# A change to a kernel

A Trainium2 kernel in raw Bass. Each change is traced through the code before it is run; then its result is given, and at the end why.

## The inputs

From the reference program:

~~~python
D_MODEL = 1024
BATCH = 1
SEQ = 512
DEPTH = 2
HEAD_DIM = 64
N_Q_HEADS = 16
N_KV_HEADS = 4
Q_PER_KV = N_Q_HEADS // N_KV_HEADS
WINDOW = 128
BLOCK = 128
ROPE_THETA = 10000.0
ATTN_Q_W = N_Q_HEADS * HEAD_DIM
ATTN_KV_W = N_KV_HEADS * HEAD_DIM
CONV_DIM = D_MODEL
CONV_WIDTH = 31
IN_COLS = ATTN_Q_W + 2 * ATTN_KV_W + 2 * CONV_DIM + 2 * D_MODEL
N_KEYS = 128
N_EXPERTS = N_KEYS * N_KEYS
N_RET_HEADS = 8
D_KEY = 256
HALF_KEY = D_KEY // 2
TOPK_HALF = 16
TOPK = 16
PEER_CHUNK = 128
EPS = 1e-6
NEG_INF = -1e30
kernel_name = "hybrid_swa_conformer_peer_adaln"
_drawn_inputs = setup_inputs
def setup_inputs(seed: int = 0) -> dict:
    key = jax.random.key(seed)
    ks = jax.random.split(key, 24)
    f32 = jnp.float32
    D = D_MODEL
    def nrm(k, shape, scale):
        return jax.random.normal(k, shape, f32) * scale
    x = jax.random.normal(ks[0], (BATCH, SEQ, D), f32)
    c = jax.random.normal(ks[1], (BATCH, D), f32)
    offset = jax.random.randint(ks[2], (BATCH, 1), 0, 1024, dtype=jnp.int32)
    positions = (jnp.arange(SEQ, dtype=jnp.int32)[None, :] + offset).astype(jnp.int32)
    return {
        "x": x,
        "c": c,
        "positions": positions,
        "ada_w": nrm(ks[3], (DEPTH, D, 6 * D), 0.5 * D ** -0.5),
        "ada_b": nrm(ks[4], (DEPTH, 6 * D), 0.01),
        "norm_mix_g": 1.0 + nrm(ks[5], (DEPTH, D), 0.05),
        "w_in": nrm(ks[6], (DEPTH, D, IN_COLS), D ** -0.5),
        "q_norm_g": 1.0 + nrm(ks[7], (DEPTH, HEAD_DIM), 0.05),
        "k_norm_g": 1.0 + nrm(ks[8], (DEPTH, HEAD_DIM), 0.05),
        "attn_sinks": nrm(ks[9], (DEPTH, N_Q_HEADS), 0.5),
        "w_o_attn": nrm(ks[10], (DEPTH, ATTN_Q_W, D), ATTN_Q_W ** -0.5),
        "conv_w": nrm(ks[11], (DEPTH, CONV_WIDTH, CONV_DIM), CONV_WIDTH ** -0.5),
        "conv_b": nrm(ks[12], (DEPTH, CONV_DIM), 0.01),
        "conv_ln_g": 1.0 + nrm(ks[13], (DEPTH, CONV_DIM), 0.05),
        "conv_ln_b": nrm(ks[14], (DEPTH, CONV_DIM), 0.01),
        "w_o_conv": nrm(ks[15], (DEPTH, CONV_DIM, D), CONV_DIM ** -0.5),
        "w_out": nrm(ks[16], (DEPTH, D, D), D ** -0.5),
        "norm_ffn_g": 1.0 + nrm(ks[17], (DEPTH, D), 0.05),
        "peer_w_query": nrm(ks[18], (DEPTH, D, N_RET_HEADS * D_KEY), D ** -0.5),
        "peer_sub_keys": nrm(ks[19], (DEPTH, N_RET_HEADS, 2, N_KEYS, HALF_KEY), HALF_KEY ** -0.5),
        "peer_u": nrm(ks[20], (DEPTH, N_EXPERTS, D), D ** -0.5),
        "peer_v": nrm(ks[21], (DEPTH, N_EXPERTS, D), 0.5),
    }
def setup_inputs(seed=0):
    import zlib
    import numpy as np
    out = dict(_drawn_inputs(seed))
    spreads = {}
    factors = {'ada_b': 3.225,
     'norm_mix_g': 3.809,
     'q_norm_g': 8.0,
     'k_norm_g': 8.0,
     'attn_sinks': 8.0,
     'conv_b': 8.0,
     'conv_ln_g': 3.986,
     'conv_ln_b': 8.0}
    for name, (base, spread) in spreads.items():
        noise = np.random.default_rng([zlib.crc32(name.encode()), seed]).standard_normal(out[name].shape)
        drawn = base * np.exp(spread * noise) if base else spread * noise
        out[name] = __import__('jax').numpy.asarray(drawn.astype(out[name].dtype))
    for name, factor in factors.items():
        out[name] = (out[name] * factor).astype(out[name].dtype)
    return out
~~~

## The kernel

This version passes the check below. Parts that the changes do not touch are left out, as marked.

~~~python
from contextlib import ExitStack
import numpy as np
import concourse.bass as bass
from concourse import mybir
F32 = mybir.dt.float32
F32R = mybir.dt.float32r
U32 = mybir.dt.uint32
I32 = mybir.dt.int32
ALU = mybir.AluOpType
ACT = mybir.ActivationFunctionType
AX = mybir.AxisListType.X
P = 128
DEPTH, D, T = 2, 1024, 512
C = D // P
HEAD, NKV, R = 64, 4, 4
NB = T // P
TAPS = 31
PAD = TAPS - 1
NKEYS = 128
RH, TOPK = 8, 16
EPS = 1e-6
LOWEST = -3.0e38
EARLY = 2
FIRST_GATES = 4
ND = T - P
NBD = NB - 1
GROUP = 8
GROUPS = ND // GROUP
U_ROUTE = 40
C_FIRST, C_TILES = 43, 75
HALF = 64
HALF_GROUPS = HALF // GROUP
STORED = ND // HALF - 2
NS = STORED * HALF
PARTS = 8
PART = NKEYS // PARTS
# ... lines 37 to 42 stand in the diff
LN_STEPS = 2 * C
PAIRS = ((0, 3, TOPK), (3, TOPK, 4))
CAND = sum((a1 - a0) * b for a0, a1, b in PAIRS)
ROW4 = PAIRS[1][0] * TOPK // 4 - PAIRS[1][0]
DOTS_FIRST, DOTS_BY_GROUP = 4, 114
TOP_STEPS = RH * 45 + NB * 65 + 2
I_K, I_V, I_Q = 2 * EARLY, 2 * EARLY + 2, 2 * EARLY + 4
I_GLU = I_Q + C - 2 * EARLY
I_AG = 28
I_AO = I_AG + FIRST_GATES
I_AP = I_AO + FIRST_GATES
I_CG = 44
I_CP = I_CG + 2 * FIRST_GATES
I_OUT = 60
I_QRY = 68
I_U = 84
# ... lines 59 to 64 stand in the diff
O_LG = O_CB + C
O_LB = O_LG + C
O_QG = O_LB + C
O_KG = O_QG + 1
O_SK = O_KG + 1
O_AB = O_SK + NKV * R
O_UB = O_AB + 6 * C
O_VB = O_UB + 1
PL = O_VB + 1
UNITS = NB * NKV
EARLY_TAPS = (0, 0, 0, 0, 5, 4, 3, 2, 2, 2, 2, 3, 3, 3, 3, 3)
UNIT_TAPS = (7, 7, 7, 6) + (8,) * (UNITS - 4)
GATE_TAPS = 7
ADDED = {5: (1, 2, 3, 4), 6: (5,)}
MIDDLE_LOADS = {54: (0, 1), 56: (2, 3), 58: (4, 5, 6), 60: (7, 8, 9, 10), 62: (11, 12, 13, 14),
                64: (15, 16, 17, 18), 66: (19, 20, 21, 22), 67: (23,), 69: (24, 25, 26), 71: (27,),
                76: (28,), 78: (29,), 80: (30,), 82: (31,)}
MIDDLE_USES = {53: (0, 1, 2), 55: (3, 4, 5, 6), 57: (7, 8, 9, 10), 59: (11, 12, 13, 14),
               60: (15, 16), 61: (17, 18), 62: (19, 20), 63: (21, 22), 64: (23,),
               70: (24,), 72: (25,), 74: (26,), 76: (27,), 78: (28,), 80: (29,), 82: (30,), 84: (31,)}
def gate_tile(c):
    return 2 * c if c < EARLY else I_GLU + 2 * c
def unit(u):
    p, n, half = u // (2 * NB), u // 2 % NB, u % 2
# ... lines 89 to 122 left out
def build_trunk(nc, stream, u_rows, ada, params_d, keys_d, con_d, x_d, c_d, pos_d, c_scr, g_scr, out_d):
    with ExitStack() as ctx:
        region_base = [nc.sbuf_base]
        def at(name, off_kb, shape, dt=F32):
            return nc.alloc_sbuf_tensor_at(name, shape, dt, offset=off_kb)
        def sem(name):
            return ctx.enter_context(nc.semaphore(name))
# ... lines 130 to 139 left out
        h_hi = keep("h_hi", [P, C, T], F32R)
        h_lo_base = cur[0]
        h_lo = keep("h_lo", [P, C, T], F32R)
        raw_base = cur[0]
        raw = keep("raw", [P, 4, C, P])
        w_lo = at("w_lo", raw_base, [P, 4, C, P], F32R)
        w_hi = keep("w_hi", [P, 4, C, P], F32R)
# ... lines 147 to 154 left out
        spare = keep("spare", [P, 32])
# ... lines 156 to 163 left out
        sq_base = cur[0]
# ... lines 165 to 170 left out
        base = cur[0]
        KB = 1024
        assert base + 91 * KB <= nc.sbuf_usable_end, (base, nc.sbuf_usable_end)
        o_hi = at("o_hi", base, [P, C, T], F32R)
        o_lo = at("o_lo", base + 16 * KB, [P, C, T], F32R)
        qT = at("qT", base + 32 * KB, [P, C, T])
        kT = at("kT", base + 48 * KB, [P, 2, P + T])
        vn = at("vn", base + 53 * KB, [P, NB + 1, NKV * HEAD])
        uT = at("uT", base + 58 * KB, [P, C, PAD + T])
        n_hi = at("n_hi", base + 58 * KB, [P, C, T], F32R)
        yT = at("yT", base + 75 * KB, [P, C, T])
        n_lo = at("n_lo", base + 75 * KB, [P, C, T], F32R)
        vT = at("vT", base, [P, 2, T])
        qg = at("qg", base + 8 * KB, [P, 2, T])
        agate = at("agate", base + 58 * KB, [P, FIRST_GATES, T])
        scores_sb = [hs[:].rearrange("p a (b k) -> p (a b) k", b=2), sq[:].rearrange("p a (b k) -> p (a b) k", b=2)]
        pT = hx[:].rearrange("p b (r q) -> p b r q", r=R)
        turns = at("turns", base + 14 * KB, [P, T])
        rows0 = at("rows0", base + 16 * KB, [P, ADA_1, D])
        pos_i = at("pos_i", base + 8 * KB, [P, T], I32)
        ang = at("ang", base + 10 * KB, [P, T])
        turn = at("turn", base + 12 * KB, [P, T])
        cgate = at("cgate", base + 48 * KB, [P, FIRST_GATES, T])
        middle = [qT[:, 0:2].rearrange("p a t -> p (a t)"), cgate[:, 0:2].rearrange("p a t -> p (a t)"),
                  qT[:, 2:4].rearrange("p a t -> p (a t)"), cgate[:, 2:4].rearrange("p a t -> p (a t)")]
        S_ring = at("S_ring", base, [P, 8, NB, NKEYS])
        qk = at("qk", base + 16 * KB, [P, 4, T])
        v16 = at("v16", base + 24 * KB, [P, NB, 2 * RH, TOPK])
        i16 = at("i16", base + 28 * KB, [P, NB, 2 * RH, TOPK], U32)
        eq = at("eq", base + 32 * KB, [P, RH * TOPK, TOPK])
        cand = at("cand", base + 40 * KB, [P, RH, CAND])
        small = base + 48 * KB
        i16f = at("i16f", small, [P, 2 * RH, TOPK])
        t16 = at("t16", small + 1024, [P, RH, TOPK])
        p16 = at("p16", small + 1536, [P, RH, TOPK], U32)
        shifted = at("shifted", small + 2048, [P, 3, RH * TOPK], U32)
        parts = at("parts", small + 3584, [P, 3, RH * TOPK])
        abf = at("abf", small + 5120, [P, 2, RH * TOPK])
        line4 = at("line4", small + 6144, [P, RH * TOPK])
        esum = at("esum", small + 6656, [P, 2, RH])
        row_no = at("row_no", small + 6784, [P, 2, P])
        routed = at("routed", small + 8192, [P, NB, 3, RH * TOPK])
        ijg = at("ijg", base + 64 * KB, [P, 3, ND])
        g_out = at("g_out", base + 68 * KB + 512, [P, 2, ND])
        sparse = base + 71 * KB + 512
        ids_u = at("ids_u", sparse, [P, P], U32)
        ids_v = at("ids_v", sparse + 512, [P, P], U32)
        g_sp = at("g_sp", sparse + 1024, [P, P])
# ... lines 219 to 224 stand in the diff
        coef = at("coef", base + 84 * KB, [P, 2, ND])
        cf_hi = [at(f"cf_hi{k}", base + kb, [P, ND], F32R) for k, kb in
                 enumerate((64 * KB, 64 * KB + 1536, 87 * KB, 88 * KB + 512))]
        cf_lo = [at("cf_lo0", rstd_base, [P, ND], F32R), at("cf_lo1", base + 67 * KB, [P, ND], F32R),
                 at("cf_lo2", h_lo_base + 4928, [P, ND], F32R), at("cf_lo3", h_lo_base + 6464, [P, ND], F32R)]
        y_sp = at("y_sp", h_lo_base, [P, D])
        w_rows = [at(f"w_rows{k}", h_hi_base + 4 * KB * k, [P, D]) for k in range(4)]
        gbuf = at("gbuf", sq_base, [P, SLOTS, D])
        x_squares = at("x_squares", sq_base, [P, C, T])
        h_tok = at("h_tok", h_lo_base, [P, C, T])
        ps = ctx.enter_context(nc.psum_tensor("ps", [P, 8, 512], F32))
        ident = con[:, K_ID:K_ID + P]
        mean = con[:, K_MEAN:K_MEAN + P]
        eps = con[:, K_EPS:K_EPS + 1]
        eps_k = con[:, K_EPSK:K_EPSK + 1]
        eps_q = con[:, K_EPSQ:K_EPSQ + 1]
        iota = con[:, K_IOTA:K_IOTA + P]
# ... lines 242 to 247 stand in the diff
        const_in = sem("const_in")
        rope_in = sem("rope_in")
        c_in = sem("c_in")
        x_in = sem("x_in")
        ada_in = [sem(f"ada_in{s}") for s in range(4)]
        last_rows = sem("last_rows")
        c_silu = sem("c_silu")
        mod_step = sem("mod_step")
        mod_add = sem("mod_add")
        mod_sum = sem("mod_sum")
        rope_step = sem("rope_step")
        rope_sin = sem("rope_sin")
        lay = sem("lay")
        x_upd = sem("x_upd")
        sq_done = sem("sq_done")
        sq_used = sem("sq_used")
        sq_added = sem("sq_added")
        rt_done = sem("rt_done")
        rs_done = sem("rs_done")
        diag_done = sem("diag_done")
        late_gate = sem("late_gate")
        ln_root = sem("ln_root")
        ln_inv = sem("ln_inv")
# ... lines 271 to 314 left out
        mrg_lo = sem("mrg_lo")
        key_in = sem("key_in")
        r_mm = sem("r_mm")
        r_ev = sem("r_ev")
        s_read = sem("s_read")
        top_step = sem("top_step")
        g_exp = sem("g_exp")
        rt_ready = sem("rt_ready")
        rt_tr = sem("rt_tr")
        rt_ev = sem("rt_ev")
        g_st = [sem(f"gelu_stored{s}") for s in range(2)]
        lr_done = sem("lr_done")
        c_mm = sem("c_mm")
        c_ev = sem("c_ev")
        c_st = sem("c_stored")
        cg_in = [sem(f"cg_in{s}") for s in range(4)]
        cg_free = sem("cg_free")
        cf_hid = sem("cf_hid")
        cf_ready = sem("cf_ready")
        out_st = sem("out_st")
        id_r = sem("id_r")
        h_tr = sem("h_tr")
        h_ev = sem("h_ev")
        ids_in = sem("ids_in")
# ... lines 339 to 344 stand in the diff
        y_tr = sem("y_tr")
        v_rows = stream.rearrange("n p c q -> (n p) (c q)")
        block = ctx.enter_context(nc.Block())
        @block.sync
        def _(sp):
            sp.dma_start(pos_i[:], pos_d.broadcast_to([P, T])).then_inc(rope_in, 16)
            sp.dma_start(con[:], con_d).then_inc(rope_in, 16)
            sp.dma_start(cact[:], c_d.broadcast_to([P, D])).then_inc(c_in, 16)
            for n in range(ADA_1):
                if n == 12:
                    sp.dma_start(xT[:], x_d).then_inc(x_in, 16)
                    sp.dma_start(params[:], params_d).then_inc(const_in, 16)
                if n == 14:
                    for i in range(2):
                        sp.dma_start(raw[:, i], stream[i]).then_inc(loaded[i], 16)
                sp.dma_start(rows0[:, n], ada[n]).then_inc(ada_in[n // 4] if n < 14 else last_rows, 16)
            sp.wait_ge(primed, 1)
            with sp.Fori(0, DEPTH) as l:
                def load(s, g):
                    n = sp.snap(g)
                    sp.wait_ge(tile_done, n + 1)
                    sp.dma_start(raw[:, s], stream[n]).then_inc(loaded[s], 16)
                def load_rows(s, g, used):
                    n = sp.snap(g)
# ... lines 369 to 379 left out
                with sp.Fori(1, 52 // 4) as r:
                    for s in range(4):
                        load(s, l * NT + 4 * r + s)
                for i in range(52, I_U):
# ... lines 384 to 386 left out
                with sp.Fori(I_U // 4, (I_U + U_ROUTE) // 4 + 1) as r:
# ... lines 388 to 395 left out
                for u in range(U_ROUTE + 4, NKEYS + 4):
                    load(u % 4, l * NT + I_U + u)
# ... lines 398 to 405 left out
                for j in (4, 5):
                    load_cg(j % 4, j, l * (NKEYS + 4) + j + 1)
                def w_loads(r, k0=0, k1=32, rows=True):
                    for k in range(k0, k1):
                        load(k % 4, l * NT + I_W + 32 * r + k + 4)
                        if 32 * r + k + 6 < NKEYS if k1 < 32 else True:
                            load_cg((k + 2) % 4, 32 * r + k + 6, l * (NKEYS + 4) + 32 * r + k + 7)
                        if rows and k % 8 == 6:
                            n = ADA_ALL + k // 8 + 4
                            load_rows(k // 8, l * ADA_ALL + n + 4 * r, l * ADA_ALL + n - 2 + 4 * r)
                w_loads(0, 0, 1, False)
                for n in range(4):
                    load_rows(n, l * ADA_ALL + ADA_ALL + n, l * ADA_ALL + ADA_ALL + n - 2)
                w_loads(0, 1)
                with sp.Fori(1, 3) as r:
                    w_loads(r)
                w_loads(3, 0, 28, False)
                load(0, l * NT + NT)
                load(1, l * NT + NT + 1)
            for c in range(C):
                sp.wait_ge(x_upd, DEPTH * C + c + 1)
                sp.dma_start(out_d[:, c], xT[:, c]).then_inc(out_st, 16)
            sp.wait_ge(out_st, 16 * C)
# ... lines 429 to 434 stand in the diff
                def low(s, g):
                    high = pool.snap(g + 1)
# ... lines 437 to 450 stand in the diff
                        out=gbuf[:, n % SLOTS], out_offset=None, in_=table,
                        in_offset=bass.IndirectOffsetOnAxis(ap=ids[:, k:k + 1], axis=0)).then_inc(row_in[n % SLOTS], 16)
                for u in range(U_ROUTE):
# ... lines 454 to 460 stand in the diff
                    pool.wait_ge(room, l * (2 * P - SLOTS) + n - SLOTS + 1)
                    pool.wait_ge(row_used, l * 2 * P + n + 1)
                    nc.gpsimd.tensor_tensor(spare[:, 16:17], spare[:, 17:18], spare[:, 18:19], ALU.add).then_inc(room, 1)
                    gather(n)
        @block.tensor
        def _(pe):
            pe.wait_ge(rope_in, 32)
            def token_sums(b, squares, first, last):
                for tt in range(NB):
                    mm = nc.tensor.matmul(ps[:, b, 2 * tt:2 * tt + 2], squares[:, tt * P:(tt + 1) * P],
                                          mean[:, 0:2], start=first and tt == 0, stop=last and tt == NB - 1)
                return mm
            for c in range(C):
                pe.wait_ge(sqx_done, c + 1)
                mm = token_sums(0, x_squares[:, c], c == 0, c == C - 1)
            mm.then_inc(sqx_used, 1)
# ... lines 477 to 490 stand in the diff
                        nc.tensor.matmul(ps[:, b, 0:n], wh, lo[:, c, t0:T], start=False, stop=False)
                        mm = nc.tensor.matmul(ps[:, b, 0:n], wl, hi[:, c, t0:T], start=False, stop=c == C - 1)
                    mm.then_inc(tile_done, 1)
                def first_pair(i, hi, lo, highs, chunks):
                    for q in range(2):
                        pe.wait_ge(bank_read[q], l * (NE // 2) + i // 2 + 1)
                    pe.wait_ge(lo_done, l * NT + i + 6)
                    for c in range(C):
                        pe.wait_ge(highs[0], highs[1] + c + 1)
                        for q in range(2):
                            nc.tensor.matmul(ps[:, q], w_hi[:, (i + q) % 4, c], hi[:, c], start=c == 0, stop=False)
                            nc.tensor.matmul(ps[:, q], w_lo[:, (i + q) % 4, c], hi[:, c], start=False, stop=False)
                        pe.wait_ge(chunks[0], chunks[1] + c + 1)
                        for q in range(2):
                            mm = nc.tensor.matmul(ps[:, q], w_hi[:, (i + q) % 4, c], lo[:, c], start=False, stop=c == C - 1)
# ... lines 506 to 512 stand in the diff
                            product(s, l * NT + 4 * r + s, l * (NE // 2) + 2 * r + s // 2 + 1, hi, lo,
                                    ready if s == 0 else None)
                def spread(b, k):
                    for tt in range(NB):
                        pe.wait_ge(diag_done, NB * k + tt + 1)
                        mm = nc.tensor.matmul(ps[:, b, tt * P:(tt + 1) * P], mean, rstd[:, tt * P:(tt + 1) * P],
                                              start=True, stop=True)
                    mm.then_inc(rs_wide, 1)
                spread(7, 2 * l)
                def feature_sum(k):
                    pe.wait_ge(qsq, l * 10 + k + 1)
                    if k < 2:
                        mm = nc.tensor.matmul(ps[:, 7 - 4 * k], con[:, K_BLK:K_BLK + P], sq[:, k % 2], start=True, stop=True)
                    else:
                        p, r = (k - 2) // R, (k - 2) % R
                        for n in range(NB):
                            col = 2 * NB * R * p + 2 * R * n + 2 * r
                            mm = nc.tensor.matmul(ps[:, 7 - 2 * p, col:col + 2], sq[:, k % 2, n * P:(n + 1) * P],
                                                  con[:, K_BLK:K_BLK + P:HEAD], start=True, stop=True)
                    mm.then_inc(qss, 1)
                def rotate(k):
                    if k < 2:
                        pe.wait_ge(qn, l * 2 + k + 1)
# ... lines 536 to 581 left out
                first_pair(0, h_hi, h_lo, (hhi_done, 2 * l * C), (h_ready, 2 * l * C))
                for i in range(2, I_Q + C):
                    proj(i, h_hi, h_lo)
# ... lines 585 to 605 left out
                for u in range(UNITS):
# ... lines 607 to 609 left out
                    proj(I_Q + C + u, h_hi, h_lo)
                    values(u)
                def pairs(i0, n, hi, lo):
                    with pe.Fori(i0 // 4, i0 // 4 + n // 2) as r:
                        for s in range(4):
                            a, b = (h_hi, h_lo) if s % 2 == 0 else (hi, lo)
                            product(s, l * NT + 4 * r + s, l * (NE // 2) + 2 * r + s // 2 + 1, a, b)
# ... lines 617 to 625 left out
                proj(I_CG, h_hi, h_lo)
                proj(I_CG + 1, h_hi, h_lo)
                for c in range(4, C):
                    channel_sum(c)
                proj(I_CG + 2, h_hi, h_lo)
# ... lines 631 to 636 left out
                proj(I_CG + 3, h_hi, h_lo)
# ... lines 638 to 643 left out
                proj_loop(I_OUT + 4, I_QRY, o_hi, o_lo)
# ... lines 645 to 648 left out
                spread(6, 2 * l + 1)
                def half_scores(hp):
                    if hp == 0:
                        pe.wait_ge(key_in, 16 * l + 16)
                    if hp >= 4:
                        pe.wait_ge(r_ev, l * 16 + hp - 3)
                    pe.wait_ge(bank_read[hp % 2], read_no(I_QRY + hp))
                    for tt in range(NB):
                        mm = nc.tensor.matmul(ps[:, 2 + hp % 4, tt * P:(tt + 1) * P], qk[:, hp % 4, tt * P:(tt + 1) * P],
                                              keys[:, hp], start=True, stop=True)
                    mm.then_inc(r_mm, 1)
                first_pair(I_QRY, h_hi, h_lo, (hhi_done, 2 * l * C + C), (h_ready, 2 * l * C + C))
                half_scores(0)
                for i in range(I_QRY + 2, I_U):
                    proj(i, h_hi, h_lo)
                    half_scores(i - 1 - I_QRY)
                half_scores(I_U - 1 - I_QRY)
                pe.wait_ge(id_r, 1)
                for c in range(C):
                    cols = slice((c % 4) * P, (c % 4 + 1) * P)
                    nc.tensor.matmul(ps[:, 6 + c // 4, cols], h_hi[:, c, 0:P], ident_r[:], start=True, stop=False)
                    mm = nc.tensor.matmul(ps[:, 6 + c // 4, cols], h_lo[:, c, 0:P], ident_r[:], start=False, stop=True)
                mm.then_inc(h_tr, 1)
                def u_tiles(u0, n):
# ... lines 673 to 679 stand in the diff
                    pe.wait_ge(lr_done, l * GROUPS + g + 1)
                    for q in range(2):
                        pe.wait_ge(c_ev, l * 2 * GROUPS + 2 * g + q + 1)
                        for t in range(4):
                            slot = GROUP * (g % 2) + 4 * q + t
# ... lines 685 to 691 stand in the diff
                    if u == U_ROUTE + 2:
                        for tt in range(1, NB):
                            pe.wait_ge(rt_ready, l * NBD + tt)
                            for k in range(3):
                                mm = nc.tensor.transpose(ps[:, 2 + tt, k * P:(k + 1) * P], routed[:, tt, k], ident)
                            mm.then_inc(rt_tr, 1)
                    while g < GROUPS and group_tile(g) == u:
                        c_group(g)
                        g += 1
                W_ORDER = tuple(range(2, C)) + (0, 1)
                def experts(s, j, g, first, last):
                    pe.wait_ge(cf_ready, j + 5)
                    pe.wait_ge(lo_done, g + 5)
                    for c in range(C) if last else W_ORDER:
                        if first and c < 2:
                            pe.wait_ge(bank_read[c], (l + 1) * (NE // 2) + 1)
                        nc.tensor.matmul(ps[:, c, P:T], w_hi[:, s, c], cf_hi[s][:], start=first, stop=False)
                        nc.tensor.matmul(ps[:, c, P:T], w_hi[:, s, c], cf_lo[s][:], start=False, stop=False)
                        mm = nc.tensor.matmul(ps[:, c, P:T], w_lo[:, s, c], cf_hi[s][:], start=False, stop=last)
                        if last:
                            if c == C - 1:
                                mm.then_inc(tile_done, 1)
                            if c == 0:
                                pe.wait_ge(row_used, (l + 1) * 2 * P + 4)
# ... lines 716 to 723 left out
                with pe.Fori(1, NKEYS // 4 - 1) as r:
# ... lines 725 to 737 left out
        def _(act):
            act.wait_ge(c_in, 16)
            nc.scalar.activation(cact[:], cact[:], ACT.Silu).then_inc(c_silu, 1)
            for k, dst in enumerate((sinT, cosT)):
                act.wait_ge(rope_sin, 2 * k + 1)
                nc.scalar.activation(dst[:], turn[:], ACT.Sin).then_inc(rope_sin, 1)
            act.wait_ge(rope_in, 32)
            nc.scalar.copy(ident_r[:], ident).then_inc(id_r, 1)
            def root_table():
                nc.scalar.activation(spare[:, 30:31], eps, ACT.Sqrt)
            def squares_of_x(c):
                nc.scalar.activation(x_squares[:, c], xT[:, c], ACT.Square).then_inc(sqx_done, 1)
            root_table()
            act.wait_ge(x_in, 16)
            for c in range(C):
                squares_of_x(c)
            act.wait_ge(primed, 1)
            for i in range(2):
                act.wait_ge(loaded[i], 16)
                nc.scalar.copy(w_hi[:, i], raw[:, i]).then_inc(hi_done, 1)
            with act.Fori(0, DEPTH) as l:
                def read_no(i):
                    return l * (NE // 2) + i // 2 + 2
                def high(s, g):
                    nc.scalar.copy(w_hi[:, s], raw[:, s]).then_inc(hi_done, 1)
# ... lines 763 to 768 stand in the diff
                def token_root(b):
                    nc.scalar.activation(rs[:], ps[:, b, 0:2 * NB], ACT.Sqrt, scale=1.0 / D ** 2,
                                         bias=eps).then_inc(rt_done, 1)
                def modulated(w):
                    act.wait_ge(lay, 3 * l + w + 2)
                    for c in range(C):
                        n = (2 * l + w) * C + c
                        act.wait_ge(hx_done, n + 1)
                        if c >= 2:
                            act.wait_ge(h_ready, (2 * l + w) * C + c - 1)
                        nc.scalar.activation(hs[:, c % 2], hx[:, c % 2], ACT.Identity, scale=gs[:, w, c:c + 1],
                                             bias=md[:, 3 * w * C + c:3 * w * C + c + 1]).then_inc(hs_done, 1)
                        act.wait_ge(hs_done, n + 1)
                        nc.scalar.copy(h_hi[:, c], hs[:, c % 2]).then_inc(hhi_done, 1)
                act.wait_ge(sqx_used, l + 1)
                token_root(0)
                modulated(0)
                def sigmoid(tile, dst, buffer_read):
                    act.wait_ge(bank_read[1], buffer_read)
                    act.wait_ge(tile_done, l * NT + tile + 5)
                    nc.scalar.activation(dst, ps[:, 0], ACT.Sigmoid).then_inc(bank_read[0], 1)
                def key_root(k):
                    act.wait_ge(qss, l * 10 + k + 1)
                    nc.scalar.activation(hs[:, k], ps[:, 7 - 4 * k], ACT.Sqrt, scale=1.0 / HEAD, bias=eps_k).then_inc(qrt, 1)
# ... lines 793 to 804 left out
                def normalise(u):
                    sc = scores_sb[u % 2][:, :, own(unit(u)[0]):]
                    act.wait_ge(a_den, 3 * (l * UNITS + u) + 3)
                    for r in range(R):
                        ins = nc.scalar.mul(sc[:, r], sc[:, r], st[:, u % 2, 5, r:r + 1])
# ... lines 810 to 815 left out
                for i in range(I_Q + C):
# ... lines 817 to 826 left out
                    else:
# ... lines 828 to 835 left out
                        nc.scalar.mul(qg[:, k % 2], ps[:, b], gain).then_inc(bank_read[b], 1)
# ... lines 837 to 925 left out
                        high_at(I_CG + 2 * m + 3)
                    act.wait_ge(mrg, l * C + m + 1)
                    nc.scalar.copy(o_hi[:, m], hx[:, m % 2]).then_inc(mrg_hi, 1)
                def updated_square(c):
                    act.wait_ge(bank_read[c % 2], read_no(I_OUT + c))
                    nc.scalar.activation(x_squares[:, c], xT[:, c], ACT.Square).then_inc(sq_done, 1)
                ll = act.snap(l + 0)
                root_table()
                for i in range(I_OUT, I_QRY):
                    high_at(i + 2)
                    if i > I_OUT:
                        updated_square(i - 1 - I_OUT)
                    if i == I_OUT + 2:
                        act.wait_ge(tile_done, l * NT + I_OUT + 4)
                        act.dma_start(keys[:], keys_d[ll]).then_inc(key_in, 16)
                updated_square(C - 1)
                act.wait_ge(sq_used, l + 1)
                token_root(7)
                modulated(1)
                def half_scores_in(hp):
                    act.wait_ge(r_mm, l * 16 + hp + 1)
                    if hp >= 8:
                        act.wait_ge(s_read, l * 8 + hp // 2 - 3)
# ... lines 949 to 954 stand in the diff
                        half_scores_in(i - 1 - I_QRY)
                half_scores_in(I_U - 1 - I_QRY)
                act.wait_ge(h_tr, l + 1)
                for k in range(2):
                    nc.scalar.copy(h_tok[:, 4 * k:4 * k + 4, 0:P],
# ... lines 960 to 965 stand in the diff
                    nc.scalar.activation(g_out[:, b], ps[:, b, 0:ND], ACT.Gelu).then_inc(bank_read[b], 1)
                    act.wait_ge(bank_read[b], read_no(I_U + u))
                    act.dma_start(g_scr[u], g_out[:, b]).then_inc(g_st[b], 16)
                u = 0
                for tt in range(NB):
                    while u < EXP_TILES[tt]:
                        u_tile(u)
                        u += 1
                    act.wait_ge(g_exp, 2 * (l * NB + tt) + 1)
                    nc.scalar.activation(t16[:], t16[:], ACT.Exp).then_inc(g_exp, 1)
                while u < U_ROUTE:
                    u_tile(u)
                    u += 1
                g = 0
                while u < NKEYS:
                    u_tile(u)
                    while g < GROUPS and group_tile(g) == u:
                        hb = g // HALF_GROUPS
                        if g % HALF_GROUPS == 0:
                            act.wait_ge(c_st, (l * STORED + max(hb - 1, 0)) * 16 * PARTS + 64)
                        for q in range(2):
                            n, tok = 2 * g + q, (GROUP * g + 4 * q) % HALF
                            act.wait_ge(c_mm, l * 2 * GROUPS + n + 5)
# ... lines 989 to 1004 left out
                with act.Fori(0, NKEYS // 4 - 1) as r:
# ... lines 1006 to 1020 left out
        def _(dve):
            starts = [(bank_read[0], 1), (bank_read[1], 1), (g_st[0], 16), (g_st[1], 16), (tile_done, 4),
                      (c_mm, 4), (c_ev, 4), (cf_ready, 4), (c_st, 64), (row_used, 4), (ada_in[3], 32), (mod_step, 1), (mod_add, 1), (x_upd, C), (primed, 1)]
            for n, (counter, start) in enumerate(starts):
                nc.vector.memset(spare[:, n:n + 1], 0.0).then_inc(counter, start)
# ... lines 1026 to 1062 left out
            def first_low(i):
                dve.wait_ge(hi_done, i + 1)
                nc.vector.tensor_tensor(w_lo[:, i], raw[:, i], w_hi[:, i].bitcast(F32), ALU.subtract).then_inc(lo_done, 1)
# ... lines 1066 to 1088 left out
            with dve.Fori(0, DEPTH) as l:
                def w_low(i):
                    dve.wait_ge(hi_done, l * NT + i + 1)
                    nc.vector.tensor_tensor(w_lo[:, i % 4], raw[:, i % 4], w_hi[:, i % 4].bitcast(F32),
                                            ALU.subtract).then_inc(lo_done, 1)
# ... lines 1094 to 1100 left out
                def norm(w):
                    n = 2 * l + w
                    def h_low(c):
                        dve.wait_ge(hhi_done, n * C + c + 1)
                        nc.vector.tensor_tensor(h_lo[:, c], hs[:, c % 2], h_hi[:, c].bitcast(F32),
# ... lines 1106 to 1115 left out
                def read_no(i):
                    return l * (NE // 2) + i // 2 + 2
# ... lines 1118 to 1151 left out
                def taps(count):
                    for nth in range(tapped[0], min(tapped[0] + count, C * TAPS)):
# ... lines 1154 to 1165 left out
                    tapped[0] = min(tapped[0] + count, C * TAPS)
# ... lines 1167 to 1203 left out
                for i in range(I_Q + C):
                    w_low(i + 2)
# ... lines 1206 to 1222 left out
                for u in range(UNITS):
# ... lines 1224 to 1233 left out
                    w_low(I_Q + C + u + 2)
# ... lines 1235 to 1241 left out
                for i in range(I_AO, I_CG):
                    taps(GATE_TAPS)
                    w_low(i + 2)
# ... lines 1245 to 1252 left out
                w_low(I_CG + 2)
                taps(C * TAPS)
                dve.wait_ge(ln_mm, l * (C + 5) + C)
                for c in range(C):
                    nc.vector.tensor_tensor(yT[:, c], yT[:, c], ps[:, 7], ALU.subtract).then_inc(ln_step, 1)
                    if c == 2:
                        w_low(I_CG + 3)
                w_low(I_CG + 4)
# ... lines 1261 to 1266 left out
                w_low(I_CG + 5)
# ... lines 1268 to 1281 left out
                for m in range(C):
                    if m < FIRST_GATES:
                        i = I_CG + FIRST_GATES + m
                        w_low(i + 2)
# ... lines 1286 to 1290 left out
                    else:
                        i = I_CG + 2 * m + 1
                        w_low(i + 1)
                        w_low(i + 2)
# ... lines 1295 to 1316 left out
                for c in range(C):
# ... lines 1318 to 1320 left out
                    if i + 2 < I_QRY:
                        w_low(i + 2)
# ... lines 1323 to 1336 left out
                count = [0]
                dots = [0]
                def mark(ins):
                    count[0] += 1
                    ins.then_inc(top_step, 1)
                def settle():
                    dve.wait_ge(top_step, l * TOP_STEPS + count[0])
                def guard():
                    mark(nc.vector.memset(spare[:, 0:1], 0.0))
# ... lines 1346 to 1370 left out
                for b in range(RH):
# ... lines 1372 to 1376 left out
                    nc.vector.memset(spare[:, 21 + b:22 + b], 0.0).then_inc(s_read, 1)
                    middle_rows(I_QRY + 2 * b + 2)
# ... lines 1379 to 1429 left out
                        mark(nc.vector.tensor_reduce(routed[:, tt, p], eq[:], AX, ALU.add))
                        settle()
                    if tt == 0:
                        mark(nc.vector.scalar_tensor_tensor(out=row_no[:, 0], in0=routed[:, 0, 0], scalar=float(NKEYS),
                                                            in1=routed[:, 0, 1], op0=ALU.mult, op1=ALU.add))
                        mark(nc.vector.scalar_tensor_tensor(out=row_no[:, 1], in0=routed[:, 0, 1], scalar=float(P),
                                                            in1=routed[:, 0, 0], op0=ALU.mult, op1=ALU.add))
                        settle()
                        nc.vector.tensor_scalar(ids_v[:], row_no[:, 1], lp[:, O_VB:O_VB + 1], None, ALU.add)
                        nc.vector.tensor_scalar(ids_u[:], row_no[:, 0], lp[:, O_UB:O_UB + 1], None,
                                                ALU.add).then_inc(ids_in, 1)
                    dve.wait_ge(g_exp, 2 * (l * NB + tt) + 2)
                    mark(nc.vector.tensor_reduce(esum[:, 1], t16[:], AX, ALU.add))
                    settle()
                    mark(nc.vector.reciprocal(esum[:, 0], esum[:, 1]))
                    settle()
                    gates = g_sp[:] if tt == 0 else routed[:, tt, 2]
                    ins = nc.vector.tensor_tensor(gates.rearrange("t (h k) -> t h k", h=RH), t16[:],
                                                  esum[:, 0].rearrange("t (h o) -> t h o", o=1)
                                                  .broadcast_to([P, RH, TOPK]), ALU.mult)
                    if tt >= 1:
                        ins.then_inc(rt_ready, 1)
                assert count[0] == TOP_STEPS, count[0]
                def u_low(u):
# ... lines 1454 to 1460 stand in the diff
                lows = U_ROUTE + 3
                dve.wait_ge(h_ev, 2 * l + 2)
                for n in range(DOTS_FIRST):
                    dot()
                    if n == 1:
                        u_low(lows)
                        lows += 1
                for tt in range(1, NB):
                    dve.wait_ge(rt_tr, l * NBD + tt)
                    nc.vector.tensor_copy(ijg[:, :, P * (tt - 1):P * tt],
                                          ps[:, 2 + tt, 0:3 * P].rearrange("k (c t) -> k c t", c=3)).then_inc(rt_ev, 1)
                dve.wait_ge(rt_ev, (l + 1) * NBD)
                cube = [P, GROUP, NKEYS]
                for g in range(GROUPS):
                    while lows <= min(group_tile(g) + 1, NKEYS - 1):
                        u_low(lows)
                        lows += 1
                    at8 = slice(GROUP * (g % 2), GROUP * (g % 2) + GROUP)
                    i8 = ijg[:, 0, GROUP * g:GROUP * (g + 1)].rearrange("k (t o) -> k t o", o=1).broadcast_to(cube)
                    dve.wait_ge(c_mm, l * 2 * GROUPS + 2 * g + 2)
                    nc.vector.tensor_tensor(oneL[:, at8], line.broadcast_to(cube), i8, ALU.is_equal)
                    for t in range(GROUP):
                        tok = GROUP * g + t
                        last_one = nc.vector.tensor_scalar(oneR[:, GROUP * (g % 2) + t], iota, ijg[:, 1, tok:tok + 1],
# ... lines 1485 to 1511 left out
                def weight_low(k, r):
                    dve.wait_ge(hi_done, l * NT + I_W + 4 * r + k + 1)
                    nc.vector.tensor_tensor(w_lo[:, k % 4], raw[:, k % 4], w_hi[:, k % 4].bitcast(F32),
                                            ALU.subtract).then_inc(lo_done, 1)
# ... lines 1516 to 1532 left out
                nc.vector.memset(spare[:, 0:1], 0.0)
# ... lines 1534 to 1542 left out
                with dve.Fori(0, 3) as r:
# ... lines 1544 to 1558 left out
                w_low(NT)
                w_low(NT + 1)
# ... lines 1561 to 1621 left out
~~~

## The check

Each version is built for the chip and then run in the instruction-level simulator with its race detector on. The run must end, and the outputs must be finite and agree with the reference within bounds. A version can fail by a data race, a semaphore race, a deadlock, NaN or inf, wrong values, a read of memory that it has not written, or a refusal by the build. The simulator fills memory that was never written with NaN and refuses most reads of bytes that still belong to an earlier tile.

## Change 1, to the kernel above

~~~diff
--- before.py
+++ after.py
@@ -37,6 +37,7 @@
 EXP_TILES = (8, 16, 24, 33)
 SLOTS = 4
 GATHER_TILE = 20
+ADDED_FIRST, ADDED_MOVE = 72, 100
 ADA_ALL = 6 * C
 ADA_1 = 2 * C
 ADA_2 = 6 * C
@@ -59,6 +60,8 @@
 I_W = I_U + NKEYS
 NT = I_W + NKEYS
 NE = I_W
+ADDED_END = I_U + U_ROUTE
+ADDED_EACH = (ADDED_END - ADDED_FIRST) // 4
 O_GN = 0
 O_CW = O_GN + 2 * C
 O_CB = O_CW + C * TAPS
@@ -219,6 +222,7 @@
         a_sp = at("a_sp", sparse + 1536, [P, P])
         stage = at("stage", base, [P, 2, NKEYS, HALF])
         keys = at("keys", base + 74 * KB, [P, 2 * RH, NKEYS])
+        w_add = [at("w_add0", sq_base, [P, 4, C, P], F32R), at("w_add1", base + 74 * KB, [P, 4, C, P], F32R)]
         oneL = at("oneL", base + 74 * KB, [P, 16, P])
         oneR = at("oneR", base + 82 * KB, [P, 16, P])
         cg = at("cg", base + 74 * KB, [P, 4, NS + ND])
@@ -242,6 +246,8 @@
         loaded = [sem(f"tile_loaded{s}") for s in range(4)]
         hi_done = sem("hi_done")
         lo_done = sem("lo_done")
+        neg_done = sem("neg_done")
+        lo_added = [sem(f"lo_added{s}") for s in range(4)]
         tile_done = sem("tile_done")
         bank_read = [sem(f"bank_read{b}") for b in range(2)]
         primed = sem("primed")
@@ -339,6 +345,7 @@
         row_in = [sem(f"row_in{s}") for s in range(SLOTS)]
         row_used = sem("row_used")
         room = sem("room")
+        asked = sem("asked")
         a_gelu = sem("a_gelu")
         a_coef = sem("a_coef")
         y_zero = sem("y_zero")
@@ -429,6 +436,7 @@
         @block.gpsimd
         def _(pool):
             nc.gpsimd.memset(spare[:, 20:21], 0.0).then_inc(room, 1)
+            nc.gpsimd.memset(spare[:, 31:32], 0.0).then_inc(asked, 1)
             nc.gpsimd.memset(spare[:, 15:20], 0.0).then_inc(lo_done, 4)
             pool.wait_ge(lo_done, 4)
             with pool.Fori(0, DEPTH) as l:
@@ -437,14 +445,21 @@
                     pool.wait_ge(hi_done, high)
                     nc.gpsimd.tensor_tensor(w_lo[:, s], raw[:, s], w_hi[:, s].bitcast(F32),
                                             ALU.subtract).then_inc(lo_done, 1)
+                def add_raw(i):
+                    pool.wait_ge(asked, l * (ADDED_END - ADDED_FIRST) + i - ADDED_FIRST + 1)
+                    pool.wait_ge(neg_done, l * (ADDED_END - ADDED_FIRST) + i - ADDED_FIRST + 1)
+                    nc.gpsimd.tensor_tensor(spare[:, 31:32], spare[:, 17:18], spare[:, 18:19], ALU.add).then_inc(asked, 1)
+                    nc.gpsimd.dma_start(w_add[i >= ADDED_MOVE][:, i % 4].bitcast(F32), raw[:, i % 4],
+                                        accum_op=ALU.add).then_inc(lo_added[i % 4], 16)
                 pool.wait_ge(hhi_done, 2 * l * C + 1)
                 nc.gpsimd.tensor_tensor(spare[:, 19:20], spare[:, 17:18], spare[:, 18:19], ALU.add)
                 nc.gpsimd.memset(uT[:, :, 0:PAD], 0.0).then_inc(pad0, 1)
                 pool.wait_ge(lo_done, l * NT + I_QRY + 4)
                 nc.gpsimd.tensor_tensor(spare[:, 15:16], spare[:, 17:18], spare[:, 18:19], ALU.add)
-                with pool.Fori(I_QRY // 4, I_U // 4) as r:
-                    for s in range(4):
-                        low(s, l * NT + 4 * r + s)
+                for i in range(I_QRY, ADDED_FIRST):
+                    low(i % 4, l * NT + i)
+                for i in range(ADDED_FIRST, I_U):
+                    add_raw(i)
                 def gather(n):
                     table, ids, k = (u_rows, ids_u, n) if n < P else (v_rows, ids_v, n - P)
                     nc.gpsimd.indirect_dma_start(
@@ -454,7 +469,7 @@
                     if u == GATHER_TILE:
                         pool.wait_ge(ids_in, l + 1)
                         pool.wait_ge(row_used, l * 2 * P + SLOTS)
-                    low(u % 4, l * NT + I_U + u)
+                    add_raw(I_U + u)
                     if GATHER_TILE <= u < GATHER_TILE + SLOTS:
                         gather(u - GATHER_TILE)
                 for n in range(SLOTS, 2 * P):
@@ -477,14 +492,17 @@
             with pe.Fori(0, DEPTH) as l:
                 def read_no(i):
                     return l * (NE // 2) + i // 2 + 2
-                def product(s, g, e, hi, lo, ready=None, chunks=None, t0=0):
+                def added(i, r):
+                    return w_add[i >= ADDED_MOVE], lo_added[i % 4], (l * ADDED_EACH + r + 1) * 16
+                def product(s, g, e, hi, lo, ready=None, chunks=None, t0=0, low=None):
                     b, n = s % 2, T - t0
                     if ready is not None:
                         pe.wait_ge(*ready)
                     pe.wait_ge(bank_read[b], e)
-                    pe.wait_ge(lo_done, g + 5)
+                    w_low, at_low, count = low or (w_lo, lo_done, g + 5)
+                    pe.wait_ge(at_low, count)
                     for c in range(C):
-                        wh, wl = w_hi[:, s, c], w_lo[:, s, c]
+                        wh, wl = w_hi[:, s, c], w_low[:, s, c]
                         if chunks is not None:
                             pe.wait_ge(chunks[0], chunks[1] + c + 1)
                         nc.tensor.matmul(ps[:, b, 0:n], wh, hi[:, c, t0:T], start=c == 0, stop=False)
@@ -506,7 +524,8 @@
                             if c == C - 1:
                                 mm.then_inc(tile_done, 1)
                 def proj(i, hi, lo, chunks=None):
-                    product(i % 4, l * NT + i, l * (NE // 2) + i // 2 + 1, hi, lo, chunks=chunks)
+                    product(i % 4, l * NT + i, l * (NE // 2) + i // 2 + 1, hi, lo, chunks=chunks,
+                            low=added(i, (i - ADDED_FIRST) // 4) if i >= ADDED_FIRST else None)
                 def proj_loop(i0, i1, hi, lo, ready=None):
                     with pe.Fori(i0 // 4, i1 // 4) as r:
                         for s in range(4):
@@ -673,7 +692,8 @@
                     with pe.Fori(0, n // 4) as r:
                         for s in range(4):
                             product(s, l * NT + I_U + u0 + 4 * r + s,
-                                    l * (NE // 2) + (I_U + u0) // 2 + 2 * r + s // 2 + 1, h_hi, h_lo, t0=P)
+                                    l * (NE // 2) + (I_U + u0) // 2 + 2 * r + s // 2 + 1, h_hi, h_lo, t0=P,
+                                    low=added(I_U + u0 + s, (I_U + u0 - ADDED_FIRST) // 4 + r))
                 def u_tile(u):
                     product(u % 4, l * NT + I_U + u, l * (NE // 2) + (I_U + u) // 2 + 1, h_hi, h_lo, t0=P)
                 def c_group(g):
@@ -685,7 +705,8 @@
                             mm = nc.tensor.matmul(ps[:, 2 + (2 * g + q) % 4, t * P:(t + 1) * P],
                                                   oneL[:, slot], oneR[:, slot], start=True, stop=True)
                         mm.then_inc(c_mm, 1)
-                u_tiles(0, U_ROUTE)
+                u_tiles(0, ADDED_MOVE - I_U)
+                u_tiles(ADDED_MOVE - I_U, ADDED_END - ADDED_MOVE)
                 g = 0
                 for u in range(U_ROUTE, NKEYS):
                     u_tile(u)
@@ -763,6 +784,9 @@
                 def high_at(i):
                     act.wait_ge(loaded[i % 4], (l * (NT // 4) + i // 4 + 1) * 16)
                     high(i % 4, l * NT + i)
+                def negative(i):
+                    act.wait_ge(hi_done, l * NT + i + 1)
+                    nc.scalar.mul(w_add[i >= ADDED_MOVE][:, i % 4], w_hi[:, i % 4].bitcast(F32), -1.0).then_inc(neg_done, 1)
                 def high_in(s, i0, r):
                     act.wait_ge(loaded[s], (l * (NT // 4) + r + i0 // 4 + 1) * 16)
                     high(s, l * NT + i0 + 4 * r)
@@ -949,6 +973,8 @@
                     nc.scalar.copy(S_ring[:, hp % 8], ps[:, 2 + hp % 4].rearrange("t (b n) -> t b n", b=NB)).then_inc(r_ev, 1)
                 for i in range(I_QRY, I_U):
                     high_at(i + 2)
+                    if i + 2 >= ADDED_FIRST:
+                        negative(i + 2)
                     act.wait_ge(tile_done, l * NT + i + 5)
                     nc.scalar.copy(qk[:, i % 4], ps[:, i % 2]).then_inc(bank_read[i % 2], 1)
                     if i > I_QRY:
@@ -960,6 +986,8 @@
                                    ps[:, 6 + k].rearrange("t (c d) -> t c d", c=4)).then_inc(h_ev, 1)
                 def u_tile(u):
                     high_at(I_U + u + 2)
+                    if u + 2 < U_ROUTE:
+                        negative(I_U + u + 2)
                     b = u % 2
                     act.wait_ge(g_st[b], (l * (NKEYS // 2) + u // 2) * 16 + 16)
                     act.wait_ge(tile_done, l * NT + I_U + u + 5)
@@ -1454,7 +1482,10 @@
                     dve.wait_ge(hi_done, l * NT + I_U + u + 1)
                     nc.vector.tensor_tensor(w_lo[:, u % 4], raw[:, u % 4], w_hi[:, u % 4].bitcast(F32),
                                             ALU.subtract).then_inc(lo_done, 1)
-                dve.wait_ge(lo_done, l * NT + I_U + U_ROUTE + 4)
+                for s in range(4):
+                    dve.wait_ge(lo_added[s], (l + 1) * ADDED_EACH * 16)
+                dve.wait_ge(lo_done, l * NT + ADDED_FIRST + 4)
+                nc.vector.memset(spare[:, 0:1], 0.0).then_inc(lo_done, ADDED_END - ADDED_FIRST)
                 u_low(U_ROUTE)
                 u_low(U_ROUTE + 1)
                 u_low(U_ROUTE + 2)
~~~

### Trace

1. The diff, hunk by hunk.
- Constants: `ADDED_FIRST` 72, `ADDED_MOVE` 100, `ADDED_END` 84+40=124, `ADDED_EACH` (124-72)//4=13.
- Buffers: `w_add0` at `sq_base`, `w_add1` at base+74 KB, each `[P, 4, C, P]` F32R, 16 KiB.
- Semaphores: `neg_done`, `lo_added[0..3]`, `asked`.
- Pool: a memset of `spare[:, 31:32]`; `add_raw(i)` issues an accumulating DMA raw -> w_add. `low` stays for tiles 68..71 and `add_raw` takes 72..123.
- PE: `product` takes `low`; `proj` and `u_tiles` pass `added(...)`; the u loop splits into 16 and 24 tiles.
- ACT: `negative(i)` writes -w_hi into w_add.
- DVE: four `lo_added` waits, a `lo_done` wait, and a memset that adds 52 to `lo_done`.

2. Tile coverage. In ACT's loop i=68..83, `negative(i + 2)` runs from i=70, giving tiles 72..85. In `u_tile`, `u + 2 < U_ROUTE` runs u=0..37, giving 86..123. That is 52 calls, ascending. Pool's `add_raw` covers 72..83 and `I_U + u` for u=0..39, also 52, ascending. So `neg_done >= l*52 + i - 72 + 1` names exactly tile i: 1 at i=72, 29 at i=100, 52 at i=123, and 53 at i=72 with l=1.

3. PE counts. `proj(72)` waits `lo_added[0] >= 16`; `proj(83)` has r=2 and waits 48 on slot 3. `u_tiles(0, 16)` starts at index (84-72)//4=3, with r=0..3 ending at 6, for tiles 84..99 in `w_add0`. `u_tiles(16, 24)` starts at 7, with r=0..5 ending at 12; tile 123 waits 13*16=208, which is also DVE's `(l + 1) * ADDED_EACH * 16` at l=0. Layer 1 starts at (13+1)*16=224. Bank counts with u0=16: (84+16)//2=50, matching tile 100. All counts agree.

4. Can two DMAs on one `lo_added[s]` be in flight together, so that partial counts mix? The Trainium skill's page on DMA warns that this can pass a wait early. Tile i+4's DMA waits `neg_done` of i+4. That follows `high_at(i+4)`, hence `loaded`, hence SP's `tile_done >= n + 1` in `load`. With `tile_done` starting at 4, that means tile i is finished, and PE only computed tile i after the full count for it. One DMA per semaphore is in flight.

5. Reuse of `raw`, `w_hi` and `w_add` slots. `w_lo` shares bytes with `raw` (`w_lo = at("w_lo", raw_base, ...)`), so `low` used to overwrite raw in place; for 72..123 raw is only read. Raw's next load waits for `tile_done`, behind PE's `lo_added` wait, so the DMA has read it. `negative(i+4)` overwrites the w_add slot after the same chain. `negative` waits on `hi_done` of its own tile, so it reads a completed w_hi. The accumulating DMA starts after `neg_done`, so its read-modify-write has no other access to those bytes.

6. Does the DMA go out before its wait is honoured? `pool.wait_ge(neg_done, ...)` precedes both the dummy add and `dma_start` on the Pool stream, so the sequencer waits before either. `asked`: the start memset gives 1, each dummy adds 1, and the next call waits for the earlier one. Column 31 is the last of 32 and collides with no printed use (0..14 DVE, 15..20 Pool, 21..28 DVE, 30 ACT).

7. `w_add0` at `sq_base`. `x_squares` covers these 16 KiB until PE's sums; ACT waits `sq_used` before `token_root(7)`. hs, sq and hx may lie inside the range, with lines 165-170 left out. The first write, `negative(72)`, comes at i=70, after ACT waited for tile 69; `first_pair` for 68 and 69 waited for all eight `hhi_done` and `h_ready`, so normalisation has finished. Could a middle-row scratch live here? `x_squares` fills the whole range during tiles 60..67 while `MIDDLE_USES` runs, so a scratch there would already clash.

8. `gbuf` occupies the same 16 KiB. The first gather follows `add_raw(104)`, whose `neg_done` comes from `negative(104)` in `u_tile(18)`. ACT finished `u_tile(17)` first and waited for tile 101. PE's reads of `w_add0` ended at tile 99, and the Trainium skill's TensorE page states that matmuls complete in program order. The gather cannot overtake them.

9. `w_add1`, base+74 to base+90 KB, below the asserted 91. `keys` uses 74..82; its last reader `half_scores(15)` precedes every u tile on PE, and `negative(100)` in `u_tile(14)` follows the wait for tile 97. yT/n_lo were finished before the query tiles. `oneL`/`oneR` are written only after DVE's `rt_tr` wait; those transposes follow `u_tile(42)`, tile 126, later than tile 123. `cg`, `coef` and `cf_hi` come later still. `g_sp` and `a_sp` end at 73.5 KB.

10. `lo_done` accounting. Pool's last increment gives l*NT + 72 + 4, which DVE waits for; then the memset adds 52, reaching l*NT + 128. `u_low(40)` makes 129 = 124+5, PE's wait for tile 124. Pool adds nothing more in that layer, so no second engine can supply these values. Next layer's Pool wait `l*NT + I_QRY + 4` still matches.

11. Is there a cycle? DVE waits for tile 123's DMA after its routing. Those DMAs need ACT's negatives and SP's loads. ACT's `EXP_TILES` waits at u=8, 16, 24 and 33 need earlier DVE routing only, and Pool's `ids_in` wait at u=20 is met in DVE's tt=0 pass before its wait for the Exp. PE's tiles up to 123 need none of DVE's new waits. No cycle.

12. Operand legality and values. The skill assigns accumulating DMA to GpSimd, and this one has equal F32 dtypes through `bitcast`, rows of 1024 elements, and SBUF on both sides. `-w_hi + raw` is the same residual that `low` computed. One difference: the DMA leaves an F32 result in a buffer read as F32R, without the rounding a DVE write makes. The residual is small beside w_hi, so any truncation costs little. Whether the build insists on a rounding producer, the Trainium skill does not say.

13. Forecast. The riskiest new access is the gather into `gbuf` over `w_add0`; it is closed by `pool.wait_ge(neg_done, ...)` for tile 104. Counts, reuse and ordering all close. What stays open is a build objection to the DMA-written F32R operand, and left-out scratch at `sq_base`. A pass is expected.

Verdict before the run: it passes the check (chance of passing: 73 in 100).

### Result

The version passed the check. It also gave the right result on a Trainium2 chip.

## Why change 1 passed

A near version failed with a data race:

~~~text
RaceCondition: Single-core race (core 0)
WRITE(spare_63) without proper synchronization with prior op WRITE(spare_63) which is Pool instruction #20, but this WRITE is only synchronized with Pool instructions through #14.
Prior Instruction I-3331 :  PL TensorTensor wait:S[neg_done]>=R[Pool_tmp_3327] out=[dt.float32@spare_63_set+21:[[32, 128], [1, 1]]] in=[dt.float32@spare_63_set+17:[[32, 128], [1, 1]], dt.float32@spare_63_set+18:[[32, 128], [1, 1]]] op=AluOpType.add  update:S[asked]++1
Current Instruction I-19786 : DVE Memset wait:S[top_step]>=R[DVE_tmp_19783] out=[dt.float32@spare_63_set+21:[[32, 128], [1, 1]]] mode=Const constant=0  update:S[s_read]++1
~~~

From that version to this one:

~~~diff
--- before.py
+++ after.py
@@ -437,5 +437,5 @@
         def _(pool):
             nc.gpsimd.memset(spare[:, 20:21], 0.0).then_inc(room, 1)
-            nc.gpsimd.memset(spare[:, 21:22], 0.0).then_inc(asked, 1)
+            nc.gpsimd.memset(spare[:, 31:32], 0.0).then_inc(asked, 1)
             nc.gpsimd.memset(spare[:, 15:20], 0.0).then_inc(lo_done, 4)
             pool.wait_ge(lo_done, 4)
@@ -449,5 +449,5 @@
                     pool.wait_ge(asked, l * (ADDED_END - ADDED_FIRST) + i - ADDED_FIRST + 1)
                     pool.wait_ge(neg_done, l * (ADDED_END - ADDED_FIRST) + i - ADDED_FIRST + 1)
-                    nc.gpsimd.tensor_tensor(spare[:, 21:22], spare[:, 17:18], spare[:, 18:19], ALU.add).then_inc(asked, 1)
+                    nc.gpsimd.tensor_tensor(spare[:, 31:32], spare[:, 17:18], spare[:, 18:19], ALU.add).then_inc(asked, 1)
                     nc.gpsimd.dma_start(w_add[i >= ADDED_MOVE][:, i % 4].bitcast(F32), raw[:, i % 4],
                                         accum_op=ALU.add).then_inc(lo_added[i % 4], 16)
~~~

The place where the near version broke was the scratch column that Pool's dummy add writes before each accumulating DMA. `add_raw` issues `nc.gpsimd.tensor_tensor(spare[:, 31:32], ...)` 52 times per layer, while DVE works through its routing code. In that code DVE executes `nc.vector.memset(spare[:, 21 + b:22 + b], 0.0).then_inc(s_read, 1)` for b from 0 to 7, so columns 21 to 28 belong to DVE.

The near version put the dummy add and its opening memset in `spare[:, 21:22]`. Its message names exactly that pair: a Pool `TensorTensor` with out at `spare_63_set+21`, which increments `asked`, and a DVE `Memset` at `spare_63_set+21`, which increments `s_read`. DVE was synchronised with Pool only through #14, while the earlier write was #20. At b = 0 the two engines write one column with no wait between them.

The rule comes from the message: two writes to the same bytes by different engines need an ordering wait, even if nobody uses the value. In this version column 31 has no other printed writer; column 30 holds ACT's `root_table` output. Successive Pool writes to column 31 are ordered by `pool.wait_ge(asked, ...)`.

The trace in hindsight. The forecast was right. Step 6 decided it: "Column 31 is the last of 32 and collides with no printed use", with columns 21..28 given to DVE, which is the near version's fault.

Recounted: 52 tiles, 13 per slot, 208 at tile 123, 224 at tile 72 of layer 1, and 124+5 = 129 for tile 124 all hold. 

Step 7 rested on left-out lines about scratch near `sq_base` and closed by an inference from `x_squares`; step 12 left the build's view of the DMA-written F32R operand open. The result settles both for this version: it built, passed the race detector, and gave the right result on a chip.

To carry over. When a change adds a dummy instruction with a scratch output, list every engine's writes to that scratch tensor, expanding indices such as `21 + b` over their loop, and check that each shared column has a wait between its writers.
